# A change to a kernel

A Trainium2 kernel in raw Bass. Each change is traced through the code before it is run; then its result is given, and at the end why.

## The inputs

From the reference program:

~~~python
D_MODEL = 1024
BATCH = 1
SEQ = 256
DEPTH = 2
HEAD_DIM = 64
A_WIDTH = D_MODEL // 2
A_HEADS = A_WIDTH // HEAD_DIM
CHUNK = 128
B_WIDTH = D_MODEL // 2
CONV_WIDTH = 31
IN_WIDTH = 2 * A_WIDTH + 2 * B_WIDTH
ATTN_HEADS = D_MODEL // HEAD_DIM
DILATED_PATTERNS = ((128, 1), (512, 4), (2048, 16))
BLOCK = 128
ROPE_THETA = 10000.0
D_FF = 2816
FFN_CONV_WIDTH = 3
EPS = 1e-6
NEG = -1e30
DEPTH_2 = 1
N_BRANCH = 3
BRANCH_WIDTH = 512
SSM_HEADS = 8
SSM_HEAD_DIM = 64
SSM_INNER = 512
SSM_GROUPS = 2
SSM_STATE = 128
SSM_CONV = 4
SSD_CHUNK = 128
SSM_XBC = SSM_INNER + 2 * SSM_GROUPS * SSM_STATE
SB_HEADS = 4
SB_HEAD_DIM = 128
SB_INNER = 512
SB_BLOCK = 128
GDN_HEADS = 4
GDN_HEAD_DIM = 128
GDN_INNER = 512
GDN_CONV = 4
GDN_CHUNK = 64
MOE_GROUPS = 4
EXPERTS_PER_GROUP = 8
N_EXPERTS = 32
MOE_TOP_K = 2
EXPERT_FF = 512
MOE_BLOCK = 128
IN_SPLITS = (SSM_INNER, SSM_XBC, SSM_HEADS, 3 * SB_INNER, 3 * GDN_INNER, GDN_HEADS, GDN_HEADS, GDN_INNER, N_BRANCH * D_MODEL)
def setup_inputs(seed=0):
    out = dict(first_inputs(seed))
    for name, value in second_inputs(seed + 1).items():
        if name != "x":
            out[name + "_2"] = value
    return out
def setup_inputs(seed=0):
    import zlib
    import numpy as np
    out = dict(_drawn_inputs(seed))
    spreads = {}
    factors = {'even_b_in': 2.859,
     'even_v_ln_g': 6.631,
     'even_v_ln_b': 7.511,
     'even_b_s': 4.526,
     'even_conv_ln_g': 4.176,
     'even_conv_ln_b': 5.17,
     'odd_norm_g': 6.122,
     'ffn_norm_g': 2.906,
     'ffn_conv_b': 2.672,
     'norm_mix_2': 7.35,
     'norm_ffn_2': 6.083,
     'ssm_conv_b_2': 32.589,
     'ssm_d_2': 64.0,
     'ssm_norm_2': 29.573,
     'sb_q_norm_2': 8.0,
     'sb_k_norm_2': 8.0,
     'gdn_norm_2': 8.0,
     'b_group_2': 64.0,
     'b_router_2': 8.0}
    for name, (base, spread) in spreads.items():
        noise = np.random.default_rng([zlib.crc32(name.encode()), seed]).standard_normal(out[name].shape)
        drawn = base * np.exp(spread * noise) if base else spread * noise
        out[name] = jnp.asarray(drawn.astype(out[name].dtype))
    for name, factor in factors.items():
        out[name] = (out[name] * factor).astype(out[name].dtype)
    return out
~~~

## The kernel

This version passes the check below. Parts that the changes do not touch are left out, as marked.

~~~python
from contextlib import ExitStack
import numpy as np
import concourse.bass as bass
from concourse import mybir
F32 = mybir.dt.float32
F32R = mybir.dt.float32r
I32 = mybir.dt.int32
ALU = mybir.AluOpType
ACT = mybir.ActivationFunctionType
AX = mybir.AxisListType.X
ds = bass.ds
P = 128
T = 256
NT = T // P
D = 1024
KD = D // P
# ... lines 17 to 25 left out
RING = 4
ADA0 = 24
E = 32
EG = 4
# ... lines 30 to 35 stand in the diff
QKV1 = OUT0 + KD + 3 * KF
ADA1 = QKV1 + 3 * KD
OUT1 = ADA1 + 48 - ADA0
BLOCK2 = OUT1 + KD + 3 * KF
# ... lines 40 to 58 left out
def const_arrays():
# ... lines 60 to 78 left out
    out = {
        "eps": np.full((P, 1), EPS), "one": np.ones((P, 1)), "ones": np.ones((P, P)),
        "ident": j == t, "mean512": np.full((P, P), 1.0 / HALF),
# ... lines 82 to 87 left out
        "iota": np.tile(np.arange(P) % SLOTS, (P, 1)), "iota_e": np.tile(np.arange(E), (P, 1)),
# ... lines 89 to 103 left out
    def __call__(self, sem, k=1):
# ... lines 105 to 108 left out
class Arena:
    def __init__(self, tensor, size):
        self.t, self.at, self.size = tensor, 0, size
    def take(self, n):
        self.at += n
        assert self.at <= self.size, self.at
        return self.t[:, self.at - n:self.at]
def program(nc, A, out):
    cols, ncols = col_layout()
    consts = const_arrays()
    ctx = ExitStack()
    with ctx:
        def sb(name, shape, dt=F32):
            return ctx.enter_context(nc.sbuf_tensor(name, shape, dt))
        def sem(name):
            return ctx.enter_context(nc.semaphore(name))
        x = sb("x", [P, KD, T])
        h = sb("h", [P, KD, T])
        sq = sb("sq", [P, KD, T])
        rs = sb("rs", [P, 4, T])
        cat = sb("cat", [P, KD, T])
        ring = sb("ring", [P, RING, D])
        colp = sb("colp", [P, ncols])
        nconst = sum(v.shape[1] for v in consts.values())
        cst = sb("cst", [P, nconst])
        rows = sb("rows", [P, NROWS])
        mod = sb("mod", [P, 48])
        gains = sb("gains", [P, 2 * KD])
        modraw = sb("modraw", [P, 24, 32])[:, :, :]
        c_act = sb("c_act", [P, KD])
        ARENA = 33008
        K, at = {}, 0
        for name, v in consts.items():
            K[name] = cst[:, at:at + v.shape[1]]
            at += v.shape[1]
        def col(name, i=0, n=1):
            a = cols[name][0] + i
# ... lines 146 to 149 left out
        with ExitStack() as first_block:
            def sb1(name, shape, dt=F32, stack=first_block):
                return stack.enter_context(nc.sbuf_tensor(name, shape, dt))
            w_hi, w_lo = sb1("w_hi", [P, RING, D], F32R), sb1("w_lo", [P, RING, D], F32R)
            r_hi, r_lo = sb1("r_hi", [P, KD, T], F32R), sb1("r_lo", [P, KD, T], F32R)
            with ExitStack() as mixers:
                MIXERS = 14016
                mixers_t = sb1("mixers", [P, MIXERS], stack=mixers)
# ... lines 158 to 164 stand in the diff
        consts_loaded = sem("consts_loaded")
        extra_loaded = sem("extra_loaded")
        panel_loaded = [sem(f"panel_loaded{b}") for b in range(RING)]
        panel_done = sem("panel_done")
# ... lines 169 to 206 left out
        mod_copied = sem("mod_copied")
        stored = sem("stored")
        events = {}
        def ev(name):
            if name not in events:
                events[name] = sem(name)
            return events[name]
        wsmall = sb("wsmall", [P, KD, 52])
        S2 = Arena(arena_t, ARENA)
        def buf(*shape, of=None):
            n = int(np.prod(shape))
            ap = (of or S2).take(n)
            names = "abcd"[:len(shape)]
            return ap if len(shape) == 1 else ap.rearrange(
                f"p ({' '.join(names)}) -> p {' '.join(names)}", **{k: s for k, s in zip(names[1:], shape[1:])})
        xb = buf(8, T)
        zs = buf(KH, T)
        gq = buf(12, T)
        gg = buf(KH, T)
        sq_kv = buf(12, T)
        ybr = buf(12, T)
        spin, spl, spe = buf(NT, 12), buf(NT, 12), buf(NT, 12)
        adt = buf(NT, 12)
        beta, beta_in, eg, beg, kdec = (buf(NT, 4) for _ in range(5))
        ea = buf(12)
        cums = buf(NT, 24)
        mdec, mdif, gdif = buf(NT, 8), buf(NT, 8), buf(NT, 4)
        qn = buf(1)
        g_kt, g_vt, g_er, g_kb, g_qd, g_dec, g_mt, g_at, g_d, g_dt, g_w, g_ml, g_r2 = (buf(4, T) for _ in range(13))
        g_s = buf(4, P)
        mark = S2.at
        m_xt, m_bt, m_xdd, m_g = buf(NT, HALF), buf(T), buf(HALF), buf(2, T)
        m_er, m_cd, m_h = buf(8, P), buf(8, P), buf(HALF)
        m_seg = cat
        S2.at = mark
        b_vt, b_l, b_lb, b_nk = buf(NT, HALF), buf(4, 3 * P), buf(4, 3 * P), buf(4, 3 * P)
        merged = cat
        BRANCHES = (0, 2, 1)
        gates8, gtmp = xb, zs[:, 0, :]
        gated = sem("gated")
# ... lines 247 to 269 stand in the diff
            def done(self, j=0, it=None, per=RING):
                self.eng.wait_ge(panel_done, self.n + j + 1 if it is None else it * per + (self.n + j + 1))
                return (self.n + j) % RING
# ... lines 273 to 286 left out
        def wait_split(eng, n, it=None):
# ... lines 288 to 291 left out
        a = Arena(mixers_t, MIXERS)
# ... lines 293 to 302 left out
        a = Arena(mixers_t, MIXERS)
# ... lines 304 to 307 left out
        vt1 = a.take(NT * D).rearrange("p (c f) -> p c f", c=NT)
# ... lines 309 to 314 left out
        r1 = a.take(2 * HEADS)
        block = ctx.enter_context(nc.Block())
        def statbank(n):
# ... lines 318 to 323 stand in the diff
        def _(sp):
            seen = Seen()
            n_panels = [0]
            panels_seen = Panels(sp)
            def load_panel(j=None, it=None, per=RING):
                n = n_panels[0] + (j or 0)
                slot = n % RING
# ... lines 331 to 336 left out
                if it is None:
                    src = A["panels"][n, :, :]
                else:
                    src = A["panels"][ds(it * per + n, 1), :, :].rearrange("o p k -> p (o k)")
                sp.dma_start(ring[:, slot, :], src).then_inc(panel_loaded[slot], 16)
# ... lines 342 to 346 left out
            def load_loop(count):
                with sp.Fori(0, count // RING) as it:
# ... lines 349 to 351 left out
            sp.dma_start(x[:, :, :], A["x"]).then_inc(consts_loaded, 16)
            early = 2 + P
            sp.dma_start(cst[:, 0:early], A["consts"][:, 0:early]).then_inc(consts_loaded, 16)
            sp.dma_start(colp[:, :], A["cols"]).then_inc(consts_loaded, 16)
            load_panels(4)
            sp.dma_start(cst[:, early:], A["consts"][:, early:]).then_inc(extra_loaded, 16)
            sp.dma_start(rows[:, :], A["rows"].partition_broadcast(P)).then_inc(extra_loaded, 16)
            sp.dma_start(ws0[:, :, :], A["even_w_s"]).then_inc(extra_loaded, 16)
            sp.dma_start(wsmall[:, :, :], A["w_small"]).then_inc(extra_loaded, 16)
# ... lines 361 to 382 left out
            def load_expert(e, s, before=None):
                if before is not None:
                    sp.wait_ge(M["C"], before)
                for part, dst in ((0, e_wg), (1, e_wu)):
                    sp.dma_start(dst[:, s, :, :].rearrange("p k f -> p (k f)"),
                                 A["experts"][e, part, :, :].rearrange("e p f -> p (e f)")).then_inc(M[f"gu_loaded{s}"], 16)
                if before is not None:
                    sp.wait_ge(M["E"], before)
                sp.dma_start(e_wd[:, s, :, :].rearrange("p k f -> p (k f)"),
                             A["experts"][e, 2, :, :].rearrange("e p f -> p (e f)")).then_inc(M[f"d_loaded{s}"], 16)
            for s in range(2):
                load_expert(slice(s, s + 1), s)
            with sp.Fori(1, E // 2) as it:
                for s in range(2):
                    load_expert(ds(it * 2 + s, 1), s, it * 2 + (s - 1))
            sp.wait_ge(M["flag"], 1)
            more = sp.value_load(flag_i[0:1, 0:1], min_val=0, max_val=1)
            with sp.If(more == 1):
                for p in range(1, PASSES):
                    with sp.Fori(0, E // 2) as it:
                        for s in range(2):
                            load_expert(ds(it * 2 + s, 1), s, it * 2 + (s - 1 + p * E))
            for half in range(2):
                sp.wait_ge(ev("x_out"), 4 * half + 4)
                sp.dma_start(out[:, 4 * half:4 * half + 4, :], x[:, 4 * half:4 * half + 4, :]).then_inc(stored, 16)
            sp.wait_ge(stored, 32)
        @block.tensor
        def _(pe):
# ... lines 411 to 417 left out
            def bank(b, it=None, per=1, later=0):
# ... lines 419 to 427 left out
            def split_matmul(o, w, r, start, stop):
                slot, c = w
                pe.matmul(o, w_hi[:, slot, c], r[0], start=start, stop=False, skip_group_check=True)
                pe.matmul(o, w_hi[:, slot, c], r[1], start=False, stop=False, skip_group_check=True)
                return pe.matmul(o, w_lo[:, slot, c], r[0], start=False, stop=stop, skip_group_check=True)
            def split_linear(b, first=False):
                for i in range(KD):
                    if first:
                        pe.wait_ge(h_ready, seen(h_ready))
                    mm = split_matmul(lin[b][:, 0:T], (b, slice(i * P, (i + 1) * P)), (r_hi[:, i, :], r_lo[:, i, :]),
# ... lines 438 to 446 left out
            def linear(rhs, count, k=KD, first=False):
                for m in range(count):
                    b = split_panel() if rhs is None else panel()
                    bank(b)
# ... lines 451 to 486 left out
            def ffn():
                for j in range(4):
                    b = split_panel(j)
                    bank(b)
                    split_linear(b, first=j == 0)
                with pe.Fori(1, KF // 2) as it:
# ... lines 493 to 649 left out
            def turned(dst, pairs, event):
                for i, s in enumerate(pairs):
                    mm = pe.transpose(dst[:, i * P:(i + 1) * P], s, K["ident"])
                mm.then_inc(event, 1)
# ... lines 654 to 712 left out
            for c in range(NT):
                turned(mixbank(c), [gq[:, 4 + j, c * P:(c + 1) * P] for j in range(4)], ev("g_kt_turned"))
            for c in range(NT):
                pe.wait_ge(ev("g_kt_copied"), c + 1)
                turned(mixbank(c), [gq[:, 8 + j, c * P:(c + 1) * P] for j in range(4)], ev("g_vt_turned"))
            spread(stat, lambda i, c: beta[:, c, i:i + 1], K["ident"]).then_inc(ev("g_beta_ready"), 1)
# ... lines 719 to 737 left out
            for i in range(4):
                for c in range(NT):
                    mm = pe.transpose(stat[:, i, c * P:(c + 1) * P], g_mt[:, i, c * P:(c + 1) * P], K["ident"])
# ... lines 741 to 743 left out
            blocks = [(i, slice(c * P, (c + 1) * P)) for i in range(4) for c in range(NT)]
# ... lines 745 to 772 left out
            for ch in range(4):
                c, o = ch // 2, 64 * (ch % 2)
                s = slice(ch * 64, ch * 64 + 64)
# ... lines 776 to 802 left out
            for c in range(NT):
                turned(mixbank(c), [sq_kv[:, 8 + j, c * P:(c + 1) * P] for j in range(4)], ev("b_vt_turned"))
# ... lines 805 to 807 left out
            def bbank(i):
                return mixbank(i) if i < 2 else statbank(i)
# ... lines 810 to 836 left out
            for c in range(NT):
                for i in range(KD):
                    if c == 0:
                        pe.wait_ge(h_ready, seen(h_ready))
                    mm = pe.matmul(mixbank(0)[:, c * 36:(c + 1) * 36], h[:, i, c * P:(c + 1) * P], wsmall[:, i, 16:52],
                                   start=i == 0, stop=i == KD - 1, skip_group_check=True)
            mm.then_inc(ev("logits_ready"), 1)
            panels.settled()
# ... lines 845 to 853 stand in the diff
            pe.matmul(mixbank(0)[:, E:2 * E], K["ones"], assign[:, 0, :], start=False, stop=True, skip_group_check=True)
            pe.matmul(mixbank(0)[:, 2 * E:3 * E], K["ones"], assign[:, 0, :], start=True, stop=False, skip_group_check=True)
# ... lines 856 to 871 stand in the diff
                        m = half * 4 + j
                        mm = pe.matmul(lin[m // 2][:, (m % 2) * T:(m % 2 + 1) * T], e_yb[64 * half:64 * half + 64, j * P:(j + 1) * P],
# ... lines 874 to 934 stand in the diff
        @block.scalar
        def _(act):
            seen = Seen()
            panels = Panels(act)
            def norm(src, tiles, groups=1, width=D):
# ... lines 940 to 942 left out
            def split_hi(upto):
                for n in range(next_split[0], upto):
                    next_split[0] = n + 1
                    if is_split(n):
                        act.wait_ge(panel_loaded[n % RING], 16 * (n // RING + 1))
                        act.wait_ge(panel_done, n - RING + 1)
                        act.activation(w_hi[:, n % RING, :], ring[:, n % RING, :], ACT.Copy).then_inc(w_hi_ready, 1)
            def split_hi_loop(n, it):
                act.wait_ge(panel_loaded[n % RING], it * 16 + 16 * (n // RING + 1))
                act.wait_ge(panel_done, it * RING + (n - RING + 1))
                act.activation(w_hi[:, n % RING, :], ring[:, n % RING, :], ACT.Copy).then_inc(w_hi_ready, 1)
            def stream_norm(first=False, down=False):
# ... lines 955 to 967 left out
                norm_rest(1, D)
# ... lines 969 to 976 left out
            def take(dst, func=ACT.Copy, **kw):
                b = panels.done()
                act.activation(dst, lin[b][:, 0:T], func, **kw).then_inc(bank_free[b], 1)
# ... lines 980 to 982 left out
            def tap0(dst, b, w, bias):
                act.activation(dst, lin[b][:, 0:T], ACT.Identity, bias=bias, scale=w).then_inc(tap0_done, 1)
            def ffn(l):
# ... lines 986 to 988 left out
                with act.Fori(0, KF // 2) as it:
                    for j in range(4):
# ... lines 991 to 994 left out
                        tap0(ub[:, j, :], b, colp[:, ds(it * 2 + (w2 + tile), 1)], colp[:, ds(it * 2 + (cb + tile), 1)])
# ... lines 996 to 1002 left out
                with act.Fori(0, 4) as it:
# ... lines 1004 to 1017 left out
            with act.Fori(0, ADA0 // 4) as it:
                for j in range(4):
                    b = panels.done(j, it)
                    act.activation(modraw[:, ds(it * 4 + j, 1), :].rearrange("p n c -> p (n c)"), lin[b][:, 0:32], ACT.Copy)\
# ... lines 1022 to 1029 left out
            for j in range(KH):
                act.activation(cat[:, KH + j, :], cv0[:, j, :], ACT.Silu, bias=col("cln_b", j)).then_inc(yb_ready, 1)
# ... lines 1032 to 1040 left out
            for i in range(HEADS + 2):
                if i < HEADS:
# ... lines 1043 to 1045 left out
                    for c, (a0, a1) in enumerate(((0, P), (P, 3 * P))):
# ... lines 1047 to 1049 left out
                if i < HEADS and i % 2 == 1:
                    g = i // 2
                    act.wait_ge(panel_done, panels.n + 3)
                    act.activation(modraw[:, 3 * g:3 * g + 3, :], lin[2 + g % 2][:, 0:96], ACT.Copy)\
                        .then_inc(mod_copied, 1)
                    panels.n += 3
                if i >= 2:
# ... lines 1057 to 1060 left out
                    act.activation(pt1[:, g % 4, :], statbank(g)[:, 0:SC], ACT.Copy).then_inc(pt_copied, 1)
# ... lines 1062 to 1069 left out
            def conv_tiles(dst, count, w, bias, done):
                for n in range(count + 1):
                    if n < count:
                        tap0(dst[:, n, :], panels.done(n), w(n), bias(n))
                    if n:
                        panels.taken(n - 1)
                        ins = act.activation(dst[:, n - 1, :], dst[:, n - 1, :], ACT.Silu)
# ... lines 1077 to 1082 left out
            norm_rest(1, D)
            def shifted(half):
                for k in range(KD):
                    act.wait_ge(ev("h_scaled"), half * KD + k + 1)
                    act.activation(h[:, k, :], h[:, k, :], ACT.Identity, bias=mod[:, 3 * half * KD + k:3 * half * KD + k + 1])\
# ... lines 1088 to 1140 left out
            for n in range(1, 6):
                act.wait_ge(ev("g_w_ready"), n)
                act.activation(g_w, mixp[:, :, :], ACT.Copy).then_inc(ev("g_w_copied"), 1)
                gates(0, 3 + n, 4 + n)
            act.wait_ge(ev("g_wt_ready"), 1)
            act.activation(g_w, mixp[:, :, :], ACT.Copy).then_inc(ev("g_wt_copied"), 1)
# ... lines 1147 to 1166 left out
            act.activation(b_l, b_lb, ACT.Exp).then_inc(ev("b_exp_ready"), 1)
            gates(2, 6, 12)
            gates(1, 0, 12)
            stream_norm()
# ... lines 1171 to 1200 stand in the diff
                first += (POOL_SLOT - first) % RING
                with pool.Fori(0, (end - first + RING - 1) // RING) as it:
                    pool.wait_ge(w_hi_ready, it * RING + (splits_before(first) + 1))
                    pool.tensor_tensor(w_lo[:, POOL_SLOT, :], ring[:, POOL_SLOT, :], w_hi[:, POOL_SLOT, :].bitcast(F32),
                                       ALU.subtract).then_inc(w_split_pool, 1)
        @block.vector
        def _(dve):
            seen = Seen()
            panels = Panels(dve)
            def link(ins):
                ins.then_inc(dve_step, 1)
                dve.wait_ge(dve_step, seen(dve_step))
# ... lines 1213 to 1218 left out
            def split_lo_loop(n, it=None):
# ... lines 1220 to 1223 left out
                dve.tensor_tensor(w_lo[:, n % RING, :], ring[:, n % RING, :], w_hi[:, n % RING, :].bitcast(F32), ALU.subtract)\
                    .then_inc(w_split, 1)
            def split_stream(gain):
                dve.wait_ge(rs_ready, seen(rs_ready))
                at = {}
                for k in range(KD + 2):
# ... lines 1230 to 1237 left out
                    if k >= 2:
                        dve.wait_ge(dve_step, at["hi", k - 2])
                        dve.tensor_tensor(r_lo[:, k - 2, :], h[:, k - 2, :], r_hi[:, k - 2, :].bitcast(F32), ALU.subtract)\
                            .then_inc(h_ready, 1)
            def split_rows(tiles, src):
                link(dve.tensor_copy(r_hi[:, tiles, :], src))
                return dve.tensor_tensor(r_lo[:, tiles, :], src, r_hi[:, tiles, :].bitcast(F32), ALU.subtract)
# ... lines 1245 to 1259 left out
            def ffn(l):
# ... lines 1261 to 1266 left out
                def hidden(t, it, i):
                    return t[:, ds(it * 2 + i, 1), :].rearrange("p k t -> p (k t)")
# ... lines 1269 to 1271 left out
                def hidden_lo(it, i, step):
                    dve.wait_ge(dve_step, it * 8 + step)
                    dve.tensor_tensor(hidden(hid_lo, it, i), sgf[:, i, :], hidden(hid_hi, it, i).bitcast(F32), ALU.subtract)\
                        .then_inc(act_tile, 1)
                with dve.Fori(0, KF // 2) as it:
                    step = base
                    for j in range(4):
# ... lines 1279 to 1281 left out
                        dve.scalar_tensor_tensor(ub[:, j, 1:T], lin[b][:, 0:T - 1], colp[:, ds(it * 2 + (tile + 2 * KF), 1)],
# ... lines 1283 to 1290 left out
                        dve.scalar_tensor_tensor(ub[:, j, 2:T], lin[b][:, 0:T - 2], colp[:, ds(it * 2 + tile, 1)],
# ... lines 1292 to 1306 left out
                with dve.Fori(0, 4) as it:
# ... lines 1308 to 1316 left out
            def centre(src, n):
                dve.wait_ge(mean_ready, n + 1)
                dve.tensor_tensor(xc0, src, mixp[:, 2 * n:2 * n + 1, :].broadcast_to([P, KH, T]), ALU.subtract)\
                    .then_inc(centred, 1)
                dve.wait_ge(centred, n + 1)
            def modulations(first):
                link(dve.tensor_tensor(modraw, modraw, K["diag32"].unsqueeze(1).broadcast_to([P, 24, 32]), ALU.mult))
                link(dve.tensor_reduce(mod[:, first:first + 24], modraw, AX, ALU.add))
                link(dve.tensor_tensor(mod[:, first:first + 24], mod[:, first:first + 24], col("b_ada", first, 24), ALU.add))
            for half in range(2):
                dve.memset(hc0[:, 2 * half:2 * half + 2, 0:PADC], 0.0).then_inc(act_tile, 1)
# ... lines 1328 to 1342 left out
            with dve.Fori(1, CONV) as tap:
                for j in range(KH):
                    dve.wait_ge(conv_step, tap * KH + (j - 3))
                    dve.scalar_tensor_tensor(cv0[:, j, :], hc0[:, j, ds(tap, T)], colp[:, ds(tap * KH + (cols["conv_w"][0] + j), 1)],
                                             cv0[:, j, :], ALU.mult, ALU.add).then_inc(conv_step, 1)
            dve.wait_ge(extra_loaded, 64)
            link(dve.tensor_tensor(wsm0, ws0, K["upto"].unsqueeze(1).broadcast_to([P, 8, P]), ALU.mult))
# ... lines 1350 to 1364 left out
            for half in range(2):
                for c in range(NT):
                    o = 64 * half
# ... lines 1368 to 1370 left out
            dve.tensor_tensor(cat[:, 0:KH, :], xc0, u0, ALU.mult).then_inc(ya_ready, 1)
            dve.wait_ge(ya_ready, 1)
            split_rows(slice(0, KH), cat[:, 0:KH, :]).then_inc(r_split, 1)
# ... lines 1374 to 1379 left out
            for j in range(KH):
                dve.wait_ge(yb_ready, j + 1)
                split_rows(slice(KH + j, KH + j + 1), cat[:, KH + j:KH + j + 1, :]).then_inc(r_split, 1)
# ... lines 1383 to 1479 left out
            dve.tensor_tensor(gdif, cums[:, :, 12:16], cums[:, :, 8:12], ALU.subtract).then_inc(ev("cums_copied"), 1)
# ... lines 1481 to 1505 left out
            for c in range(NT):
                dve.wait_ge(ev("m_xt_turned"), c + 1)
                dve.tensor_tensor(m_xt[:, c, :].rearrange("p (h d) -> p h d", d=HD), mixbank(c).rearrange("p (h d) -> p h d", d=HD),
                                  spl[:, c, 0:8].unsqueeze(2).broadcast_to([P, 8, HD]), ALU.mult).then_inc(ev("m_xt_copied"), 1)
            dve.wait_ge(ev("m_g_ready"), 1)
            link(dve.tensor_copy(m_bt, statbank(0)[:, 0:T]))
            dve.tensor_copy(m_g, statbank(1).rearrange("p (g t) -> p g t", g=2)).then_inc(ev("m_g_copied"), 1)
            dve.wait_ge(ev("m_xt_copied"), 1)
            dve.tensor_tensor(m_xdd.rearrange("p (h d) -> p h d", d=HD), m_xt[:, 0, :].rearrange("p (h d) -> p h d", d=HD),
                              mdec[:, 0, :].unsqueeze(2).broadcast_to([P, 8, HD]), ALU.mult).then_inc(ev("m_xdd_ready"), 1)
# ... lines 1516 to 1529 left out
            for k in range(2):
                ins = dve.tensor_tensor(m_cd[:, 4 * k:4 * k + 4, :], m_er[:, 4 * k:4 * k + 4, :],
                                        xb[:, 6 + k:7 + k, P:T].broadcast_to([P, 4, P]), ALU.mult)
# ... lines 1533 to 1537 left out
            for k in range(2):
                seg = m_seg[:, 4 * k:4 * k + 4, :]
                ins = dve.tensor_tensor(seg, seg, m_g[:, k:k + 1, :].broadcast_to([P, 4, T]), ALU.mult)
# ... lines 1541 to 1556 left out
            def per_head(ap):
                return ap.unsqueeze(2).broadcast_to([P, 4, P])
            def tokens(buf, c):
                return buf[:, 2 * c:2 * c + 2, :].rearrange("p a t -> p (a t)").rearrange("p (h d) -> p h d", h=4)
# ... lines 1561 to 1581 left out
            def masks(name):
                return K[name].unsqueeze(1).broadcast_to([P, 8, P])
# ... lines 1584 to 1592 left out
            link(dve.tensor_tensor(flat(g_dt), masks("ident"), flat(g_dt), ALU.subtract))
# ... lines 1594 to 1596 left out
            dve.tensor_tensor(flat(g_d), masks("ident"), flat(g_d), ALU.subtract).then_inc(ev("g_d_ready"), 1)
            dve.wait_ge(ev("g_d_ready"), 1)
            gate_branch(0, 0)
            for n in range(1, 6):
# ... lines 1601 to 1603 left out
                if n < 5:
                    link(dve.tensor_tensor(flat(g_ml), flat(g_mt), masks(f"lowT{n + 1}"), ALU.mult))
                    dve.wait_ge(ev("g_dd_ready"), n)
                    link(dve.tensor_tensor(g_dt, g_dt, stat[:, :, :], ALU.subtract))
                    dve.tensor_tensor(g_d, g_d, mixp[:, :, :], ALU.subtract).then_inc(ev("g_d_ready"), 1)
                    dve.wait_ge(ev("g_d_ready"), n + 1)
                else:
                    dve.tensor_tensor(g_dt, g_dt, stat[:, :, :], ALU.subtract).then_inc(ev("g_dt_final"), 1)
# ... lines 1612 to 1615 left out
            for ch in range(4):
                c, o = ch // 2, 64 * (ch % 2)
                vn, u = g_ml[o:o + 64, :, c * P:(c + 1) * P], g_kb[o:o + 64, :, c * P:(c + 1) * P]
                if ch:
                    dve.wait_ge(ev("g_ws_ready"), ch)
                    dve.tensor_tensor(vn, u, mixbank(0)[o:o + 64, :].rearrange("p (h d) -> p h d", h=4), ALU.subtract)\
# ... lines 1622 to 1656 left out
            for k in range(2):
                s = slice(2 * k, 2 * k + 2)
                dve.scalar_tensor_tensor(b_lb[:, s, :], zbanks(k), 0.0, b_l[:, s, :], ALU.min, ALU.subtract)
                ins = dve.scalar_tensor_tensor(b_nk[:, s, :], zbanks(k), 0.0, b_l[:, s, :], ALU.max, ALU.add)
            link(ins)
            before = K["before"].unsqueeze(1).broadcast_to([P, 4, P])
# ... lines 1663 to 1666 left out
            for k in range(2):
                s = slice(2 * k, 2 * k + 2)
                ins = dve.tensor_tensor(b_lb[:, s, :], b_lb[:, s, :], zbanks(k), ALU.subtract)
# ... lines 1670 to 1682 left out
            dve.memset(e_dT, 0.0).then_inc(M["dT"], 1)
            dve.memset(e_yb, 0.0).then_inc(M["yb"], 1)
            dve.memset(e_sg, 0.0).then_inc(M["hid"], 1)
            dve.memset(rankp, -1.0)
            dve.memset(wp, 0.0)
            dve.wait_ge(ev("logits_ready"), 1)
            a0 = ROWS["b_route"][0]
            link(dve.tensor_tensor(r_lg, mixbank(0)[:, 0:72].rearrange("p (c n) -> p c n", c=NT),
                                   rows[:, a0:a0 + 36].unsqueeze(1).broadcast_to([P, NT, 36]), ALU.add))
            def wide(ap, n):
                return ap.unsqueeze(2).broadcast_to([P, NT, n])
            def iota(n):
                return K["iota_e"][:, 0:n].unsqueeze(1).broadcast_to([P, NT, n])
            def first_max(onehot, values, best, n):
                link(dve.tensor_reduce(best, values, AX, ALU.max))
                link(dve.tensor_tensor(onehot, values, wide(best, n), ALU.is_equal))
                link(dve.scalar_tensor_tensor(onehot, onehot, -1000.0, iota(n), ALU.mult, ALU.add))
# ... lines 1700 to 1708 stand in the diff
                mask = r_goh[:, c, :].unsqueeze(2).broadcast_to([P, EG, E // EG])
                link(dve.tensor_tensor(dst, v, mask, ALU.mult))
            link(dve.tensor_scalar(r_goh, r_goh, -1.0, -NEG, ALU.add, ALU.mult))
            for c in range(NT):
                dst = r_ml[:, c, :].rearrange("p (g e) -> p g e", g=EG)
                mask = r_goh[:, c, :].unsqueeze(2).broadcast_to([P, EG, E // EG])
                link(dve.tensor_tensor(dst, dst, mask, ALU.add))
            first_max(r_oh1, r_ml, r_m1, E)
            link(dve.scalar_tensor_tensor(r_ml, r_oh1, NEG, r_ml, ALU.mult, ALU.add))
# ... lines 1718 to 1723 stand in the diff
            link(dve.scalar_tensor_tensor(r_rank, ranks, 1.0, assign, ALU.add, ALU.mult))
            link(dve.tensor_scalar(r_rank, r_rank, -1.0, None, ALU.add))
# ... lines 1726 to 1743 stand in the diff
            dve.wait_ge(ev("top_exp"), 1)
            link(dve.tensor_scalar(r_w1, r_e2, 1.0, None, ALU.add))
            link(dve.reciprocal(r_w1, r_w1))
            link(dve.tensor_tensor(r_w1, r_w1, r_pg, ALU.mult))
            link(dve.tensor_tensor(r_w2, r_w1, r_e2, ALU.mult))
            link(dve.tensor_tensor(r_oh1, r_oh1, wide(r_w1, E), ALU.mult))
            link(dve.tensor_tensor(r_oh2, r_oh2, wide(r_w2, E), ALU.mult))
            for p in range(PASSES):
                ins = dve.tensor_tensor(wp[:, :, p * E:(p + 1) * E], r_oh1, r_oh2, ALU.add)
            link(ins)
# ... lines 1754 to 1782 stand in the diff
                                         mod[:, 5 * KD + m:5 * KD + m + 1], x[:, m, :], ALU.mult, ALU.add)\
                    .then_inc(ev("x_out"), 1)
def kernel(**inputs):
# ... lines 1786 to 1801 left out
    def columns(w):
        n = w.shape[1] // P
        return w.reshape(KD, P, n, P).transpose(2, 1, 0, 3).reshape(n, P, D)
    def ffn(l):
        up = columns(g["ffn_w_up"][l]).reshape(2, KF, P, D).transpose(1, 0, 2, 3).reshape(2 * KF, P, D)
        return [up, g["ffn_w_down"][l].reshape(KF, P, D)]
# ... lines 1808 to 1810 left out
    stream = [_np.stack(order, axis=1).reshape(8, P, D), even[4:8], even[0:4], ada[0:ADA0], columns(g["even_w_out"][0])]
# ... lines 1812 to 1814 left out
    for i in (0, 2, 1):
        branch = g["w_branch_2"][0][i].reshape(KH, P, 4, T).transpose(2, 1, 0, 3).reshape(4, 1, P, D)
        pairs = gates[i * KD:(i + 1) * KD].reshape(4, 2, P, D)
        stream.append(_np.concatenate([branch, pairs], axis=1).reshape(12, P, D))
    stream.append(columns(g["w_out_2"][0]))
    panels = _np.ascontiguousarray(_np.concatenate(stream, axis=0))
    experts = _np.ascontiguousarray(_np.stack([
        g["w_gate_2"][0].reshape(E, KD, P, HALF).transpose(0, 2, 1, 3).reshape(E, P, KD * HALF),
        g["w_up_2"][0].reshape(E, KD, P, HALF).transpose(0, 2, 1, 3).reshape(E, P, KD * HALF),
        g["w_down_2"][0].reshape(E, KH, P, D).transpose(0, 2, 1, 3).reshape(E, P, KH * D)], axis=1))
# ... lines 1825 to 1844 left out
    return y.transpose(2, 1, 0).reshape(1, T, D)
~~~

## The check

Each version is built for the chip and then run in the instruction-level simulator with its race detector on. The run must end, and the outputs must be finite and agree with the reference within bounds. A version can fail by a data race, a semaphore race, a deadlock, NaN or inf, wrong values, a read of memory that it has not written, or a refusal by the build. The simulator fills memory that was never written with NaN and refuses most reads of bytes that still belong to an earlier tile.

## Change 1, to the kernel above

~~~diff
--- before.py
+++ after.py
@@ -30,6 +30,7 @@
 SLOTS = 64
 PASSES = T // SLOTS
 NE = E * PASSES
+QUAD = 4
 Z0, XBC0, DT0, SB0, GQ0, GAB0, GG0, BR0 = 0, 512, 1536, 1544, 3080, 4616, 4624, 5136
 LN_PANELS = 16
 OUT0 = LN_PANELS + ADA0
@@ -158,7 +159,12 @@
             hid_hi, hid_lo = sb1("hid_hi", [P, KF, T], F32R), sb1("hid_lo", [P, KF, T], F32R)
             ub = sb1("ub", [P, 4, T])
             sgf = sb1("sgf", [P, 2, T])
-        arena_t = sb("arena", [P, ARENA])
+        with ExitStack() as second_block:
+            arena_t = sb1("arena", [P, ARENA], stack=second_block)
+        MOE = 27648
+        moe_t = sb("moe_arena", [P, MOE])
+        h_tm_hi, h_tm_lo = sb("h_tm_hi", [P, NT, D], F32R), sb("h_tm_lo", [P, NT, D], F32R)
+        e_sel = sb("e_sel", [P, 2, NT, QUAD * SLOTS], F32R)
         lin = [ctx.enter_context(nc.psum_tensor(f"lin{b}", [P, 512], F32)) for b in range(4)]
         stat = ctx.enter_context(nc.psum_tensor("stat", [P, 4, T], F32))
         mixp = ctx.enter_context(nc.psum_tensor("mixp", [P, 4, T], F32))
@@ -247,23 +253,22 @@
         def zbanks(k):
             ps = (mixp, stat)[k][:, :, :].rearrange("p (b a) t -> p b (a t)", b=2)
             return ps[:, :, 0:3 * P]
-        a = Arena(arena_t, ARENA)
+        a = Arena(moe_t, MOE)
         e_wg, e_wu = buf(2, KD, HALF, of=a), buf(2, KD, HALF, of=a)
         e_wd = buf(2, KH, D, of=a)
-        h_tm = buf(NT, D, of=a)
-        e_sel, e_selw = buf(2, NT, SLOTS, of=a), buf(2, NT, P, of=a)
-        e_hg, e_hgT_flat, e_sg, e_hid, e_yb = buf(512, of=a), buf(512, of=a), buf(T, of=a), buf(T, of=a), buf(512, of=a)
-        e_hgT = e_hgT_flat.rearrange("p (j h s) -> p j h s", j=4, h=2)
+        e_selw = buf(2, NT, P, of=a)
+        e_sg, e_hid, e_yb = buf(T, of=a), buf(T, of=a), buf(512, of=a)
+        e_hgT = (cat, h)
         e_dT = buf(512, of=a)
         e_hidT = e_dT[:, 0:T].rearrange("p (j h s) -> p j h s", j=2, h=2)
-        rankp, wp = buf(NT, NE + 2, of=a), buf(NT, NE + 2, of=a)
+        rankp, wp = buf(NT, NE + 2 * QUAD, of=a), buf(NT, NE + 2 * QUAD, of=a)
         r_lg, r_ml, r_oh1, r_oh2, assign, r_rank = (buf(NT, n, of=a) for n in (36, E, E, E, E, E))
         r_goh, r_ge = buf(NT, EG, of=a), buf(NT, EG, of=a)
         r_best, r_at, r_m1, r_m2, r_e2, r_pg, r_w1, r_w2 = (buf(NT, of=a) for _ in range(8))
         r_cnt = buf(1, of=a)
         flag_i = ctx.enter_context(nc.sbuf_tensor("flag_i", [P, 1], I32))[:, :]
-        M = {n: sem(f"moe_{n}") for n in ("gu_loaded0", "gu_loaded1", "d_loaded0", "d_loaded1", "sel", "selw", "hg", "hgT",
-                                          "silu", "hid", "dT", "yb", "A", "B", "C", "D", "E", "F", "y", "flag")}
+        M = {n: sem(f"moe_{n}") for n in ("gu_loaded0", "gu_loaded1", "d_loaded0", "d_loaded1", "sel", "selw", "hgT",
+                                          "silu", "hid", "dT", "yb", "A", "C", "D", "E", "F", "y", "flag")}
         class Panels:
             def __init__(self, eng):
                 self.eng, self.n, self.free = eng, 0, [0] * 4
@@ -318,6 +323,8 @@
             return stat[:, 2 * (n % 2):2 * (n % 2) + 2, :].rearrange("p a t -> p (a t)")
         def mixbank(n):
             return mixp[:, 2 * (n % 2):2 * (n % 2) + 2, :].rearrange("p a t -> p (a t)")
+        def turn_bank(g):
+            return statbank(g - 1) if g in (1, 2) else mixbank(1)
         def downbank(n):
             return statbank(n) if n < 2 else mixbank(n)
         @block.sync
@@ -845,9 +852,9 @@
             pe.wait_ge(M["dT"], 1)
             for g in range(4):
                 pe.matmul(lin[g][:, :], e_dT[:, 0:P], cst[:, 0:512], start=True, stop=False, skip_group_check=True)
-                if g:
-                    pe.wait_ge(ev("ht_copied"), g)
-                turned(mixbank(1), [h[:, (g % 2) * 4 + j, (g // 2) * P:(g // 2 + 1) * P] for j in range(4)], ev("ht_turned"))
+                if g == 3:
+                    pe.wait_ge(ev("ht_copied"), 1)
+                turned(turn_bank(g), [h[:, (g % 2) * 4 + j, (g // 2) * P:(g // 2 + 1) * P] for j in range(4)], ev("ht_turned"))
             pe.wait_ge(ev("assigned"), 1)
             pe.matmul(mixbank(0)[:, 0:E], K["before"], assign[:, 0, :], start=True, stop=True, skip_group_check=True)
             pe.matmul(mixbank(0)[:, E:2 * E], K["before"], assign[:, 1, :], start=True, stop=False, skip_group_check=True)
@@ -856,16 +863,14 @@
             pe.matmul(mixbank(0)[:, 2 * E:3 * E], K["ones"], assign[:, 1, :], start=False, stop=True, skip_group_check=True)\
                 .then_inc(ev("ranks_ready"), 1)
             pe.wait_ge(ev("ht_copied"), 4)
-            def moe_gather(s):
-                for c in range(NT):
-                    for half in range(2):
-                        mm = pe.matmul(statbank(0)[64 * half:64 * half + 64, :], e_sel[:, s, c, :],
-                                       h_tm[:, c, half * 512:(half + 1) * 512], start=c == 0, stop=c == 1, skip_group_check=True)
+            def moe_gather(quad, part, bank):
+                for j in range(2):
+                    k = slice((2 * part + j) * P, (2 * part + j + 1) * P)
+                    for c in range(NT):
+                        for n, t in enumerate((h_tm_hi, h_tm_lo)):
+                            mm = pe.matmul(bank[:, j * T:(j + 1) * T], t[:, c, k], e_sel[:, quad % 2, c, :],
+                                           start=c == 0 and n == 0, stop=c == 1 and n == 1, skip_group_check=True)
                 mm.then_inc(M["A"], 1)
-            def moe_turn():
-                for j in range(4):
-                    mm = pe.transpose(statbank(1)[:, j * P:(j + 1) * P], e_hg[:, j * P:(j + 1) * P], K["ident"])
-                mm.then_inc(M["B"], 1)
             def moe_combine():
                 for j in range(4):
                     for half in range(2):
@@ -874,61 +879,59 @@
                                        e_dT[64 * half:64 * half + 64, T:2 * T], start=False, stop=False, skip_group_check=True)
                 return mm
             pe.wait_ge(M["sel"], 1)
-            moe_gather(0)
-            pe.wait_ge(M["hg"], 1)
-            moe_turn()
-            pe.wait_ge(M["sel"], 2)
-            moe_gather(1)
+            for part in range(4):
+                if part >= 2:
+                    pe.wait_ge(M["hgT"], part - 1)
+                moe_gather(0, part, statbank(part))
             def moe_step(it, s):
-                pe.wait_ge(M[f"gu_loaded{s}"], it * 32 + 32)
-                pe.wait_ge(M["hgT"], it * 2 + (s + 1))
-                pe.wait_ge(M["hid"], it * 2 + (s + 1))
+                quad, slot = s // QUAD, s % 2
+                pe.wait_ge(M[f"gu_loaded{slot}"], it * 128 + (s // 2 + 1) * 32)
+                pe.wait_ge(M["hgT"], it * 8 + (4 * quad + 4))
+                pe.wait_ge(M["hid"], it * 8 + (s + 1))
                 for k in range(KD):
-                    lhs = e_hgT[:, k % 4, k // 4, :]
+                    lhs = e_hgT[quad][:, k, s % QUAD * SLOTS:(s % QUAD + 1) * SLOTS]
                     for half in range(2):
                         o = mixbank(0)[64 * half:64 * half + 64, :]
-                        pe.matmul(o[:, 0:T], lhs, e_wg[:, s, k, half * T:(half + 1) * T], start=k == 0, stop=k == KD - 1,
+                        pe.matmul(o[:, 0:T], lhs, e_wg[:, slot, k, half * T:(half + 1) * T], start=k == 0, stop=k == KD - 1,
                                   skip_group_check=True)
                     for half in range(2):
                         o = mixbank(0)[64 * half:64 * half + 64, :]
-                        mm = pe.matmul(o[:, T:2 * T], lhs, e_wu[:, s, k, half * T:(half + 1) * T], start=False,
+                        mm = pe.matmul(o[:, T:2 * T], lhs, e_wu[:, slot, k, half * T:(half + 1) * T], start=False,
                                        stop=k == KD - 1, skip_group_check=True)
                 mm.then_inc(M["C"], 1)
-                pe.wait_ge(M["yb"], it * 2 + (s + 1))
-                pe.wait_ge(M["dT"], it * 2 + (s + 1))
+                pe.wait_ge(M["yb"], it * 8 + (s + 1))
+                pe.wait_ge(M["dT"], it * 8 + (s + 1))
                 moe_combine().then_inc(M["F"], 1)
-                pe.wait_ge(M["hg"], it * 2 + (s + 2))
-                moe_turn()
-                pe.wait_ge(M["hid"], it * 2 + (s + 2))
-                pe.wait_ge(M["selw"], it * 2 + (s + 1))
+                pe.wait_ge(M["hid"], it * 8 + (s + 2))
+                pe.wait_ge(M["selw"], it * 8 + (s + 1))
                 for j in range(2):
                     pe.transpose(mixbank(1)[:, j * P:(j + 1) * P], e_hid[:, j * P:(j + 1) * P], K["ident"])
                 for c in range(NT):
-                    mm = pe.transpose(mixbank(1)[:, T + c * P:T + (c + 1) * P], e_selw[:, s, c, :], K["ident"])
+                    mm = pe.transpose(mixbank(1)[:, T + c * P:T + (c + 1) * P], e_selw[:, slot, c, :], K["ident"])
                 mm.then_inc(M["D"], 1)
-                pe.wait_ge(M["sel"], it * 2 + (s + 3))
-                moe_gather(s)
-                pe.wait_ge(M[f"d_loaded{s}"], it * 16 + 16)
-                pe.wait_ge(M["dT"], it * 2 + (s + 2))
-                pe.wait_ge(M["hgT"], it * 2 + (s + 2))
+                pe.wait_ge(M["sel"], it * 2 + (quad + 2))
+                pe.wait_ge(M["hgT"], it * 8 + (s + 4))
+                moe_gather(quad + 1, s % QUAD, statbank(0))
+                pe.wait_ge(M[f"d_loaded{slot}"], it * 64 + (s // 2 + 1) * 16)
+                pe.wait_ge(M["dT"], it * 8 + (s + 2))
                 for k in range(4):
                     for half in range(2):
                         mm = pe.matmul(statbank(1)[64 * half:64 * half + 64, :], e_hidT[:, k % 2, k // 2, :],
-                                       e_wd[:, s, k, half * 512:(half + 1) * 512], start=k == 0, stop=k == 3, skip_group_check=True)
+                                       e_wd[:, slot, k, half * 512:(half + 1) * 512], start=k == 0, stop=k == 3, skip_group_check=True)
                 mm.then_inc(M["E"], 1)
             def moe_last(e):
                 pe.wait_ge(M["yb"], e + 2)
                 pe.wait_ge(M["dT"], e + 2)
                 moe_combine().then_inc(M["y"], 1)
-            with pe.Fori(0, E // 2) as it:
-                moe_step(it, 0)
-                moe_step(it, 1)
+            with pe.Fori(0, E // 8) as it:
+                for s in range(8):
+                    moe_step(it, s)
             pe.wait_ge(M["flag"], 1)
             more = pe.value_load(flag_i[0:1, 0:1], min_val=0, max_val=1)
             with pe.If(more == 1):
-                with pe.Fori(E // 2, NE // 2) as it:
-                    moe_step(it, 0)
-                    moe_step(it, 1)
+                with pe.Fori(E // 8, NE // 8) as it:
+                    for s in range(8):
+                        moe_step(it, s)
                 moe_last(NE - 1)
             with pe.Else():
                 moe_last(E - 1)
@@ -1171,30 +1174,34 @@
             shifted(1)
             for g in range(4):
                 act.wait_ge(ev("ht_turned"), g + 1)
-                act.activation(h_tm[:, g // 2, (g % 2) * 512:(g % 2 + 1) * 512], mixbank(1), ACT.Copy).then_inc(ev("ht_copied"), 1)
+                act.activation(h_tm_hi[:, g // 2, (g % 2) * 512:(g % 2 + 1) * 512], turn_bank(g), ACT.Copy).then_inc(ev("ht_hi"), 1)
             act.wait_ge(ev("route_in"), 1)
             act.activation(r_ge, r_ge, ACT.Exp).then_inc(ev("group_exp"), 1)
             act.wait_ge(ev("top_in"), 1)
             act.activation(r_e2, r_e2, ACT.Exp).then_inc(ev("top_exp"), 1)
-            act.wait_ge(M["B"], 1)
-            act.activation(e_hgT_flat, statbank(1), ACT.Copy).then_inc(M["hgT"], 1)
+            def turned_tokens(quad, part, bank):
+                act.activation(e_hgT[quad % 2][:, 2 * part:2 * part + 2, :].rearrange("p k t -> p (k t)"), bank, ACT.Copy)\
+                    .then_inc(M["hgT"], 1)
+            for part in range(4):
+                act.wait_ge(M["A"], part + 1)
+                turned_tokens(0, part, statbank(part))
             def moe_step(it, s):
-                act.wait_ge(M["C"], it * 2 + (s + 1))
-                act.wait_ge(M["hid"], it * 2 + (s + 1))
+                act.wait_ge(M["C"], it * 8 + (s + 1))
+                act.wait_ge(M["hid"], it * 8 + (s + 1))
                 act.activation(e_sg, mixbank(0)[:, 0:T], ACT.Silu).then_inc(M["silu"], 1)
-                act.wait_ge(M["B"], it * 2 + (s + 2))
-                act.activation(e_hgT_flat, statbank(1), ACT.Copy).then_inc(M["hgT"], 1)
-                act.wait_ge(M["E"], it * 2 + (s + 1))
+                act.wait_ge(M["A"], it * 8 + (s + 5))
+                turned_tokens(s // QUAD + 1, s % QUAD, statbank(0))
+                act.wait_ge(M["E"], it * 8 + (s + 1))
                 act.activation(e_yb, statbank(1), ACT.Copy).then_inc(M["yb"], 1)
-            with act.Fori(0, E // 2) as it:
-                moe_step(it, 0)
-                moe_step(it, 1)
+            with act.Fori(0, E // 8) as it:
+                for s in range(8):
+                    moe_step(it, s)
             act.wait_ge(M["flag"], 1)
             more = act.value_load(flag_i[0:1, 0:1], min_val=0, max_val=1)
             with act.If(more == 1):
-                with act.Fori(E // 2, NE // 2) as it:
-                    moe_step(it, 0)
-                    moe_step(it, 1)
+                with act.Fori(E // 8, NE // 8) as it:
+                    for s in range(8):
+                        moe_step(it, s)
         @block.gpsimd
         def _(pool):
             for first, end in ((OUT0, ADA1), (OUT1, BLOCK2)):
@@ -1700,9 +1707,16 @@
                 link(dve.tensor_reduce(r_at, onehot, AX, ALU.min))
                 link(dve.tensor_scalar(r_at, r_at, 1000.0, None, ALU.add))
                 link(dve.tensor_tensor(onehot, iota(n), wide(r_at, n), ALU.is_equal))
+            def lower_tokens(g):
+                dve.wait_ge(ev("ht_hi"), g + 1)
+                c, d = g // 2, slice((g % 2) * 512, (g % 2 + 1) * 512)
+                dve.tensor_tensor(h_tm_lo[:, c, d], turn_bank(g), h_tm_hi[:, c, d].bitcast(F32), ALU.subtract)\
+                    .then_inc(ev("ht_copied"), 1)
             groups, experts = r_lg[:, :, 0:EG], r_lg[:, :, EG:EG + E]
             first_max(r_goh, groups, r_best, EG)
             dve.tensor_tensor(r_ge, groups, wide(r_best, EG), ALU.subtract).then_inc(ev("route_in"), 1)
+            for g in range(3):
+                lower_tokens(g)
             for c in range(NT):
                 v = experts[:, c, :].rearrange("p (g e) -> p g e", g=EG)
                 dst = r_ml[:, c, :].rearrange("p (g e) -> p g e", g=EG)
@@ -1718,6 +1732,7 @@
             first_max(r_oh2, r_ml, r_m2, E)
             dve.tensor_tensor(r_e2, r_m2, r_m1, ALU.subtract).then_inc(ev("top_in"), 1)
             dve.tensor_tensor(assign, r_oh1, r_oh2, ALU.add).then_inc(ev("assigned"), 1)
+            lower_tokens(3)
             dve.wait_ge(ev("assigned"), 1)
             dve.wait_ge(ev("ranks_ready"), 1)
             ranks = mixbank(0)[:, 0:2 * E].rearrange("p (c n) -> p c n", c=NT)
@@ -1726,18 +1741,17 @@
             for p in range(PASSES):
                 ins = dve.tensor_scalar(rankp[:, :, p * E:(p + 1) * E], r_rank, -float(p * SLOTS), None, ALU.add)
             link(ins)
-            def select(dst, e):
+            def select(quad, e):
                 for c in range(NT):
-                    ins = dve.tensor_scalar(dst[:, c, :], K["iota"][:, 0:SLOTS], rankp[:, c, e], None, ALU.is_equal)
+                    ins = dve.tensor_tensor(e_sel[:, quad % 2, c, :].rearrange("p (e s) -> p e s", e=QUAD),
+                                            K["iota"][:, 0:SLOTS].unsqueeze(1).broadcast_to([P, QUAD, SLOTS]),
+                                            rankp[:, c, e].unsqueeze(2).broadcast_to([P, QUAD, SLOTS]), ALU.is_equal)
                 ins.then_inc(M["sel"], 1)
             def weigh(dst, e):
                 for c in range(NT):
                     ins = dve.tensor_scalar(dst[:, c, :], K["iota"], rankp[:, c, e], wp[:, c, e], ALU.is_equal, ALU.mult)
                 ins.then_inc(M["selw"], 1)
-            def gathered():
-                dve.tensor_copy(e_hg, statbank(0)).then_inc(M["hg"], 1)
-            select(e_sel[:, 0, :, :], slice(0, 1))
-            select(e_sel[:, 1, :, :], slice(1, 2))
+            select(0, slice(0, QUAD))
             dve.wait_ge(ev("group_exp"), 1)
             link(dve.tensor_reduce(r_pg, r_ge, AX, ALU.add))
             link(dve.reciprocal(r_pg, r_pg))
@@ -1754,29 +1768,24 @@
             link(dve.tensor_reduce(r_cnt, mixbank(0)[:, 2 * E:3 * E], AX, ALU.max))
             dve.tensor_scalar(flag_i, r_cnt, float(SLOTS), None, ALU.is_gt).then_inc(M["flag"], 1)
             weigh(e_selw[:, 0, :, :], slice(0, 1))
-            dve.wait_ge(M["A"], 1)
-            gathered()
-            dve.wait_ge(M["A"], 2)
-            dve.wait_ge(M["B"], 1)
-            gathered()
+            select(1, slice(QUAD, 2 * QUAD))
             def moe_step(it, s):
-                dve.wait_ge(M["A"], it * 2 + (s + 1))
-                select(e_sel[:, s, :, :], ds(it * 2 + (s + 2), 1))
-                dve.wait_ge(M["silu"], it * 2 + (s + 1))
+                if s % QUAD == 0:
+                    dve.wait_ge(M["A"], it * 8 + (s + 4))
+                    select(s // QUAD, ds(it * 8 + (s + 2 * QUAD), QUAD))
+                dve.wait_ge(M["silu"], it * 8 + (s + 1))
                 dve.tensor_tensor(e_hid, e_sg, mixbank(0)[:, T:2 * T], ALU.mult).then_inc(M["hid"], 1)
-                dve.wait_ge(M["D"], it * 2 + (s + 1))
+                dve.wait_ge(M["D"], it * 8 + (s + 1))
                 dve.tensor_copy(e_dT, mixbank(1)).then_inc(M["dT"], 1)
-                weigh(e_selw[:, 1 - s, :, :], ds(it * 2 + (s + 1), 1))
-                dve.wait_ge(M["A"], it * 2 + (s + 3))
-                gathered()
-            with dve.Fori(0, E // 2) as it:
-                moe_step(it, 0)
-                moe_step(it, 1)
+                weigh(e_selw[:, 1 - s % 2, :, :], ds(it * 8 + (s + 1), 1))
+            with dve.Fori(0, E // 8) as it:
+                for s in range(8):
+                    moe_step(it, s)
             more = dve.value_load(flag_i[0:1, 0:1], min_val=0, max_val=1)
             with dve.If(more == 1):
-                with dve.Fori(E // 2, NE // 2) as it:
-                    moe_step(it, 0)
-                    moe_step(it, 1)
+                with dve.Fori(E // 8, NE // 8) as it:
+                    for s in range(8):
+                        moe_step(it, s)
             dve.wait_ge(M["y"], 1)
             for m in range(KD):
                 dve.scalar_tensor_tensor(x[:, m, :], lin[m // 2][:, (m % 2) * T:(m % 2 + 1) * T],
~~~

### Trace

1. The hunks, in the diff's order.
- QUAD = 4 is added.
- `arena_t` moves into a `second_block` stack that closes. `moe_t` (27648 floats), `h_tm_hi`, `h_tm_lo` and `e_sel` are allocated after it.
- MoE buffers now come from `moe_t`; `h_tm`, `e_hg`, `e_hgT_flat` go; `e_hgT = (cat, h)`; `rankp` and `wp` widen to NE + 8; semaphores `hg` and `B` go.
- `turn_bank(g)` is added: g 0 and 3 use mixbank(1), g 1 and 2 use statbank(0) and statbank(1).
- PE: token turns use `turn_bank`; `moe_gather` now yields transposed tokens; `moe_turn` goes; loops take 8 steps.
- ACT: writes `h_tm_hi`, copies gathered parts to `e_hgT`, increments `hgT`.
- DVE: `lower_tokens`, a quad-wide `select`, and `gathered()` removed.

2. Capacity of `moe_t`. e_wg and e_wu take 16384 and e_wd 8192, making 24576. e_selw 512, e_sg/e_hid/e_yb 1024 and e_dT 512 give 26624. rankp and wp take 2·2·136 = 544, giving 27168. r_lg is 72 and the five E buffers 320, giving 27560. r_goh and r_ge add 16, the eight small ones 16, r_cnt 1: 27593. The assert at 27648 holds.

3. Does the new placement stay inside the bytes the old arena held? moe_t is 110592 B, h_tm_hi and h_tm_lo are 8192 B each, and e_sel is 2·2·256·4 = 4096 B. The sum is 131072 B, while the arena is 33008·4 = 132032 B. `wsmall = sb("wsmall", ...)` comes later. If the closed stack hands back its bytes, and no SBUF tensor is allocated in left-out lines 169 to 206, wsmall starts at arena float 32768. S2 usage: up to `ea` 13460, cums 13508, mdec/mdif/gdif 13548, qn 13549, thirteen g_ buffers 26861, g_s 27373. Then b_vt 28397, b_l 29933, b_lb 31469, b_nk 33005. So b_nk's last 237 floats would fall on wsmall's first 237. DVE writes `b_nk[:, s, :]` before PE reads `wsmall[:, i, 16:52]` for the logits, so router weights of tiles 0 to 4 would be damaged. That is a values fault, dependent on the allocator's placement.

4. Operand legality. The gather uses `t[:, c, k]` (F32R, 128 columns) against `e_sel[:, quad % 2, c, :]` (F32R, 256 columns), output `bank[:, j*T:(j+1)*T]`: 256 fp32, inside one bank. Both operands share a dtype. The j = 1 `start` clears the bank's written bits, but the j = 0 group is finished by then; the Trainium skill's PSUM page says that only bits are cleared, not data. The j = 0 values survive. `h_tm_lo` is a subtraction with one PSUM input, which VectorE allows.

5. Token turns. g = 0 goes to mixbank(1), 1 to statbank(0), 2 to statbank(1). g = 3 reuses mixbank(1) after `ht_copied` 1, which DVE gives after `ht_hi` 1, so ACT's and DVE's reads of g = 0 are over. ACT finishes its four copies before waiting on `route_in`; DVE's `lower_tokens(3)` follows the increment of `assigned`. No cycle appears.

6. Prologue gathers. Parts 0 to 3 go to statbank 0, 1, 0, 1. Part 2 waits `hgT` 1 and part 3 waits `hgT` 2. PE waited `ht_copied` 4 beforehand, so the turn banks are free. ACT waits `A` part + 1 and raises `hgT` to 4. Consistent.

7. Loop counts. Trip it = 0, s = 0: `A` reaches 5, ACT waits s + 5 = 5 and `hgT` becomes 5. At s = 4 PE waits `hgT` 8, which is the whole next quad. Middle trip it = 2, s = 4: PE waits `hgT` 24 and, for the next gather, `sel` 7. DVE has made two prologue selects plus two per trip, and its s = 4 select is the eighth; the seventh came at s = 0, so the wait is met. Last trip it = 15, s = 4: select takes `ds(132, 4)`, ending at 136, the width of rankp; the tail holds -1. `gu_loaded` grows by four loads of 32 per slot, 128 per trip, and `d_loaded` by 64. Both match.

8. Reuse of e_sel and e_hgT. At s % 4 == 0 DVE waits `A` it*8 + s + 4, so all gathers of quad s // 4 are complete before that half is rewritten. ACT writes the other e_hgT half after an `A` that follows the old quad's gate and up matmuls on PE, and matmuls complete in program order. That closes.

9. What did the removed waits protect? The old PE prologue had `pe.wait_ge(M["hg"], 1)`. Its increment was in `gathered()`, which DVE issued after `link(dve.tensor_reduce(r_cnt, mixbank(0)[:, 2 * E:3 * E], AX, ALU.max))`. So PE's first write of mixbank(0) in `moe_step` came after that read. Which wait replaces it?

10. PE's waits from the prologue gathers up to the new first `matmul` into `mixbank(0)`, with values:
- `sel` 1, given by `select(0, ...)`, which DVE issues before `group_exp` and before r_cnt.
- `hgT` 1, 2, then 4, given by ACT after `A` 1 to 4. ACT earlier waits `route_in` and `top_in`, both incremented by DVE before `assigned`, so before r_cnt.
- `gu_loaded0` 32, from a DMA with no tie to DVE's count.
- `hid` 1, given by `dve.memset(e_sg, 0.0)`, which DVE issues before it even waits for the logits.
`flag`, the increment after r_cnt, is waited on by PE only after its loop. `selw`, `dT`, `yb` and `sel` 2 are waited on after the gate matmuls or are already met.

11. The other side: after `select(0, ...)`, DVE waits `group_exp` and performs a long linked chain (r_pg, r_w1, r_w2, the products, PASSES writes of wp), then reads mixbank(0) columns 64 to 96. PE meanwhile has 32 gather matmuls, then writes `mixbank(0)[64*half:..., 0:T]` with `start=k == 0`, covering columns 64 to 96. No path of increments orders the read before the write. It is the same bytes as well as the same bank and quadrants, which the PSUM page calls a collision hazard between TensorE and VectorE. If the write lands first, the count flag can also be wrong.

12. Remaining places. The `C` write at s = 1 waits `hid` 2, given by the multiply that reads mixbank(0), so only the first entry is exposed. E writes statbank(1) at s = 0 after `hgT` 4, and later after `dT` and the earlier `yb` wait.

13. Weighing. The missing order between the r_cnt read and the first gate matmul stands on every schedule in the printed lines, and the race detector should meet it during the run. The wsmall overlap would give wrong logits, but it rests on placement and would show only when outputs are compared. The forecast is a data race on mixbank(0), with wrong values as second choice.

Verdict before the run: it fails with a data race (chance of passing: 4 in 100).

### Result

The version read memory that it had not written, or went out of bounds.

~~~text
RuntimeError: Attempt to read data for sbuf tensor wsmall (id: 33) accessed memory that's potentially conflicting with
  - arena (line 153, 
~~~

## Trying a fix

Step 3 found this: the message's `wsmall` starts at arena float 32768, inside `arena`, where `b_nk` writes. Making the later tensors total `ARENA` floats puts it past that end and past the first block. Steps 9 to 11 found a second fault, cured by `flag`.

~~~diff
--- before.py
+++ after.py
@@ -162,5 +162,5 @@
         with ExitStack() as second_block:
             arena_t = sb1("arena", [P, ARENA], stack=second_block)
-        MOE = 27648
+        MOE = ARENA - 2 * NT * D - 2 * NT * QUAD * SLOTS
         moe_t = sb("moe_arena", [P, MOE])
         h_tm_hi, h_tm_lo = sb("h_tm_hi", [P, NT, D], F32R), sb("h_tm_lo", [P, NT, D], F32R)
@@ -924,4 +924,5 @@
                 pe.wait_ge(M["dT"], e + 2)
                 moe_combine().then_inc(M["y"], 1)
+            pe.wait_ge(M["flag"], 1)
             with pe.Fori(0, E // 8) as it:
                 for s in range(8):
~~~

`MOE` becomes 33008 - 4096 - 1024 = 27888, above the 27593 needed, and `wsmall` returns to its old place without raising the old space total. The added PE wait orders the `r_cnt` read before the first gate matmul; `flag` needs only increments given before that wait, so no cycle forms. The new tensors reuse bytes of `b_vt`, `b_l`, `b_lb` and `b_nk`, and the left-out lines may hide an unordered reuse there, so some risk stays. Chance of passing: 76 in 100.

The patched version passed the check.

The run confirms the two edits together; neither ran alone, nor did a chip run them. The new `MOE` cures the overlap and leaves 295 floats unused. Allocating `wsmall` before `first_block` should remove the overlap too. Float 32768 assumes no SBUF tensor in left-out lines 169 to 206, the condition that step 3 names.

## Why change 1 failed

The stated check decides: most reads of bytes that still belong to an earlier tensor are refused, and this one was. Before the change `arena` came from `sb` and was never released, so `wsmall` had its own bytes. The DMA fills `wsmall` early, DVE writes `b_nk`, then PE reads `wsmall[:, i, 16:52]`; that read is likely the refused one.

By the code a chip would be harmed too: router weights of tiles 0 to 4 would be overwritten before use. Not run.

The trace in hindsight. Step 3 found the real cause, with the right numbers. Step 13 misranked it: "would show only when outputs are compared". The stated check refuses most reads of bytes belonging to another tensor, this one among them, so the failure comes at the read. In PE's program order the read of `wsmall[:, i, 16:52]` also stands before the gather and the first gate matmul, where the race would be met. Step 3's "a values fault" was the same slip.

Step 3 also left the placement open. The closed stack lets later tensors reuse the arena's bytes, as `first_block` does above it. Otherwise the new 131072 B would have to fit in SBUF beside the arena's 132032 B, which is more than a partition holds.

The race of steps 9 to 11 follows from the printed lines, if the left-out lines 361 to 382 do not make the first expert load wait for the `r_cnt` read: no printed wait before the first gate matmul depends on that read. The failing run did not report it, and no run tested it alone. The patched version orders the two with `pe.wait_ge(M["flag"], 1)` before the expert loop.

To carry over. When a long-lived buffer is put on a stack that closes so that others can overlay it, add up what is allocated afterwards and check every later tensor that spills into its tail while both are live. Rank such a conflict at the first read after the overwrite, not at the output comparison.
